# A change to a kernel

A Trainium2 kernel in raw Bass. Each change is traced through the code before it is run; then its result is given, and at the end why.

## The inputs

From the reference program:

~~~python
D_MODEL = 1024
BATCH = 1
SEQ = 1024
DEPTH = 2
N_MIXERS = 2
N_LRU_LAYERS = (DEPTH + N_MIXERS - 1) // N_MIXERS
N_RWKV_LAYERS = DEPTH // N_MIXERS
D_RNN = 1280
LRU_BLOCKS = 10
LRU_BLOCK = D_RNN // LRU_BLOCKS
CONV_WIDTH = 4
LRU_C = 8.0
LRU_MIN_RAD = 0.9
LRU_MAX_RAD = 0.999
RW_HEAD = 64
RW_HEADS = D_MODEL // RW_HEAD
LORA_DECAY = 64
LORA_AAA = 64
LORA_MV = 32
LORA_GATE = 160
N_SHIFT_MIX = 6
RW_GN_EPS = 64e-5
D_FF = ((8 * D_MODEL // 3 + 255) // 256) * 256
D_PLE = 256
RMS_EPS = 1e-6
_first_inputs = first_inputs
_narrow_inputs = first_inputs
DEPTH_2 = 1
CONV_WIDTH_2 = D_MODEL
CONV_SIZE = 31
SSM_WIDTH = D_MODEL // 2
SSM_GROUP = 16
SSM_GROUPS = SSM_WIDTH // SSM_GROUP
SSM_STATE = 64
DT_MIN = 0.001
DT_MAX = 0.1
LN_EPS = 1e-5
IN_SPLITS = (2 * CONV_WIDTH_2, CONV_WIDTH_2, SSM_WIDTH, SSM_WIDTH, D_MODEL, D_MODEL)
IN_WIDTH = sum(IN_SPLITS)
IN_OFFSETS = [int(v) for v in np.cumsum(IN_SPLITS)[:-1]]
_drawn_inputs = setup_inputs
def setup_inputs(seed=0):
    out = dict(first_inputs(seed))
    for name, value in second_inputs(seed + 1).items():
        if name != "x":
            out[name + "_2"] = value
    return out
def setup_inputs(seed=0):
    import zlib
    import numpy as np
    out = dict(_drawn_inputs(seed))
    spreads = {}
    factors = {'conv_b_2': 5.302,
     'conv_ln_gain_2': 3.648,
     'conv_ln_bias_2': 8.0,
     'ssm_lambda_re_2': 64.0,
     'ssm_lambda_im_2': 40.872,
     'ssm_log_dt_2': 44.208,
     'ssm_b_re_2': 57.296,
     'ssm_b_im_2': 58.672,
     'ssm_c_re_2': 58.928,
     'ssm_c_im_2': 56.64,
     'b_ssm_glu_2': 61.1,
     'post_norm_gain_2': 3.592}
    for name, (base, spread) in spreads.items():
        noise = np.random.default_rng([zlib.crc32(name.encode()), seed]).standard_normal(out[name].shape)
        drawn = base * np.exp(spread * noise) if base else spread * noise
        out[name] = jnp.asarray(drawn.astype(out[name].dtype))
    for name, factor in factors.items():
        out[name] = (out[name] * factor).astype(out[name].dtype)
    return out
~~~

## The kernel

This version passes the check below. Parts that the changes do not touch are left out, as marked.

~~~python
import numpy as np
import concourse.bass as bass
from concourse import mybir
from contextlib import ExitStack
P = 128
T = 1024
HALF = 512
D = 1024
DT = D // P
RNN = 1280
RT = RNN // P
FF = 2816
# ... lines 13 to 22 left out
HEAD = 64
# ... lines 24 to 46 left out
    def __init__(self, name, sem, base):
        self.name, self.sem, self.base = name, sem, base
    def at(self, n):
        return self.base + n
    def passed(self, n):
        self.base += n
class Chain:
    def __init__(self, eng, done, start=0):
        self.eng, self.done, self.start, self.n = eng, done, start, 0
# ... lines 56 to 59 left out
def build(nc, A, out, stop=None, start=None):
# ... lines 61 to 64 left out
    with ctx:
# ... lines 66 to 90 left out
            def __init__(self, name, kib, c):
                self.base = (nc.sbuf_base + 31) // 32 * 32
                sb(name, [P, kib * 256], fp32, c)
            def at(self, name, shape, dt, kib):
                return nc.alloc_sbuf_tensor_at(name, shape, dt, offset=self.base + int(kib * 1024))
# ... lines 96 to 112 left out
        H = sb("H", [P, DT, T])
# ... lines 114 to 123 left out
        def after(name, n):
            s = sig(name)
            return s.sem, s.at(n)
        def tick(name, by=1):
            return sig(name).sem, by
        def passed(counts):
            for name, n in counts.items():
                sig(name).passed(n)
        def dram(name, shape):
            return nc.dram_tensor(name, shape, fp32, kind="Internal").ap()
        def pcol(name, i):
            return par[:, ds(COL[name] + i, 1)]
        chain_n = []
        class Flow:
# ... lines 138 to 194 left out
            def lo(self, pl, upto):
# ... lines 196 to 207 left out
            def freed(self, turn):
                return after(f"ps_out_{self.bank_of[turn]}", self.nth[turn] + 1)
# ... lines 210 to 236 left out
            def last(self, pe, ns, xs):
# ... lines 238 to 240 left out
            def passed(self):
                n, j = len(self.strips), len(self.loads)
# ... lines 243 to 249 stand in the diff
                self.turn = self.W.extra()
            def ready(self, k):
# ... lines 252 to 260 stand in the diff
                                         in1=self.xh[:, m, :].bitcast(fp32), op0=ALU.mult, op1=ALU.subtract)\
# ... lines 262 to 268 stand in the diff
                for k in range(DT):
# ... lines 270 to 272 left out
            def tensor_norm(self, pe):
                self.W.enter(pe, self.turn)
                pe.wait_ge(*after("sum_done", (DT - 1) * (self.z + 1)))
# ... lines 276 to 291 left out
        class FeedForward:
            def __init__(self, W, l, X, Z, hid, room, beside=None):
# ... lines 294 to 316 left out
            def emit(self, block, starts, tail=None, ahead=3):
                W, X, Z, first, at_in, at_out = self.W, self.X, self.Z, self.first, self.at_in, self.at_out
# ... lines 319 to 422 left out
                def _(dve):
# ... lines 424 to 447 left out
                    for m in range(DT):
# ... lines 449 to 460 left out
                        dve.tensor_tensor(H[:, m, :], t, H[:, m, :], ALU.add).then_inc(*tick("ple_done"))
# ... lines 462 to 466 left out
            def passed(self):
                passed({"p_in": 16, "p_hi": 1, "p_lo": 1, "hid": FT, "hid_hi": FT, "hid_lo": FT,
                        "gate_act": FT + DT, "ple_done": DT})
        class Fast:
            SLOT = (2, 3, 0, 1, 3, 4, 5)
            TURN = (0, 1, 2, 0, 2, 0, 0)
# ... lines 473 to 490 stand in the diff
                return self.raw[:, k, :, 0:half * P]
            def load(self, sp, q, k):
                if q > 0:
                    if k == 0:
                        sp.wait_ge(*after("q_sum", 4 * q - 1))
                    sp.wait_ge(*after("w_lo", self.units[q - 1][(0, 4, 5, 6)[k]] + 1))
# ... lines 497 to 513 left out
            def sum4(self, dve, q):
# ... lines 515 to 556 left out
            def copy_u(self, act, q, free):
                act.wait_ge(*after("w_mm", self.units[q][3] + 1))
# ... lines 559 to 563 left out
            def passed(self):
                n = len(self.units)
# ... lines 566 to 646 stand in the diff
                w_in, w_out = A[f"ffn_in{l}"], A[f"ffn_out{l}"]
                w_gate, w_proj = A[f"ple_gate{l}"], A[f"ple_proj{l}"]
                self.place, self.group_end = [], []
                for g, (at, half) in enumerate(FAST_GROUPS):
# ... lines 651 to 658 stand in the diff
                    for h in range(2):
# ... lines 660 to 671 left out
            def version(self, q):
                return self.lasts.index(q) + 1 if q in self.lasts else None
            def emit(self, block, tail, ahead=3):
                W, X, Z, fast, lr = self.W, self.X, self.Z, self.fast, self.lr
                at_gate, at_proj, inner, count = self.at_gate, self.at_proj, self.inner, self.count
                cap = at_proj[-1] + ahead
                p, ph, pl_, gate, up, g = self.p, self.ph, self.pl_, self.gate, self.up, self.g
                e, s, hx, lx, units = fast.e, fast.s, fast.hx, fast.lx, fast.units
# ... lines 680 to 687 stand in the diff
                    if q == 0:
# ... lines 689 to 695 left out
                def _(sp):
                    def load_x(v, i):
# ... lines 698 to 701 left out
                            sp.wait_ge(*after("hx_s", 16 * n))
# ... lines 703 to 724 stand in the diff
                    W.load(sp, at_proj[-1])
                @block.tensor
                def _(pe):
# ... lines 728 to 734 stand in the diff
                    Z.side_by_side(pe, at_gate[0])
                    Z.tensor_norm(pe)
# ... lines 737 to 743 left out
                def _(act):
                    def silu(q, z):
                        act.wait_ge(*after("q_g", 2 * q + z + 1))
                        act.activation(g[:, :, z, :], g[:, :, z, :], ACT.Silu).then_inc(*tick("q_silu"))
# ... lines 748 to 756 left out
                    def high(v, i):
# ... lines 758 to 806 stand in the diff
                    act.wait_ge(*after("p_in", 16))
                    act.activation(ph, p, ACT.Copy).then_inc(*tick("p_hi"))
# ... lines 809 to 815 left out
# ... lines 816 to 843 stand in the diff
                @block.vector
                def _(dve):
                    def wide(h):
                        return X.rms[:, h * HALF:(h + 1) * HALF].unsqueeze(1).to_broadcast([P, 2, HALF])
                    def gates(q, h):
                        t = fast.turns[q][1 if h == 0 else 2]
# ... lines 850 to 856 stand in the diff
                        dve.wait_ge(*W.freed(t))
                        dve.tensor_tensor(g[:, :, h, :], g[:, :, h, :], wide(h), ALU.mult).then_inc(*tick("q_g"))
                    def ups(q):
                        dve.wait_ge(*after("q_p", q + 1))
                        for j in range(2):
                            dve.wait_ge(*(after("q_7a", q + 1) if j == 0 else after("w_mm", units[q][5] + 1)))
                            dve.tensor_tensor(s[:, j, :], W.half(fast.turns[q][0], j), s[:, j, :], ALU.add).then_inc(*tick("q_c22"))
# ... lines 864 to 890 left out
                        dve.tensor_tensor(o, o, e[:, :, :], ALU.add).then_inc(*tick("q_c11" if h == 0 else "q_efree"))
                    def add_third(q):
                        o = rows(q, 1, 1)
                        for j in range(2):
                            dve.wait_ge(*(after("q_7a", q + 1) if j == 0 else after("w_mm", units[q][5] + 1)))
                            dve.tensor_tensor(o[:, j, :], W.half(fast.turns[q][0], j), o[:, j, :], ALU.add).then_inc(*tick("q_c22"))
                        dve.wait_ge(*after("q_p", q + 1))
                        dve.wait_ge(*after("q_c22", 2 * q + 2))
                        dve.tensor_tensor(o, o, s[:, :, :], ALU.add).then_inc(*tick("q_sfree"))
                    def add_last(q):
                        t, o = fast.turns[q][0], rows(q, 1, 0)
                        dve.wait_ge(*after("w_mm", units[q][6] + 1))
                        dve.tensor_tensor(o, fast.bank(q, 0), o, ALU.add).then_inc(*W.out(t))
# ... lines 904 to 912 stand in the diff
                            gates(q, 0)
# ... lines 914 to 929 stand in the diff
                            add_third(q)
                        if more:
# ... lines 932 to 934 left out
                        else:
# ... lines 936 to 943 stand in the diff
                    for m in range(DT):
# ... lines 945 to 947 left out
                        Z.scaled(dve, t, at_gate[m]).then_inc(*W.out(W.turn_of[at_gate[m]]))
# ... lines 949 to 952 left out
                        dve.tensor_tensor(H[:, m, :], t, H[:, m, :], ALU.add).then_inc(*tick("ple_done"))
# ... lines 954 to 957 left out
            def passed(self):
# ... lines 959 to 965 stand in the diff
                self.W, self.total, self.square = W, total, square
            def plan(self):
                self.turn = self.W.extra()
            def scalar(self, act, m):
                act.wait_ge(*after("ple_done", m + 1))
                if m >= 2:
                    act.wait_ge(*after("tail_sum", m - 1))
                act.activation(self.total if m == 0 else self.square, H[:, m, :], ACT.Square).then_inc(*tick("tail_sq"))
# ... lines 974 to 990 left out
            def passed(self):
                passed({"tail_sq": DT, "tail_sum": DT - 1, "tail_mean": 1, "tail_r": 1})
        R_, G_ = (dram(f"rwd_{n}", [DT, P, T]) for n in "rg")
        PAIRS = T // (2 * CHUNK)
# ... lines 995 to 1002 left out
        class TimeMixIn:
            MU = {"r": 0, "w": 1, "k": 2, "v": 3, "a": 4, "g": 5}
            def __init__(self, W, xh, xl, tail, pre, stage, early, late):
# ... lines 1006 to 1298 left out
                    def low(z, k, src):
                        dve.wait_ge(*after("tm_hi", DT * z + k + 1))
                        dve.tensor_tensor(xl[:, k, :], src, xh[:, k, :].bitcast(fp32), ALU.subtract).then_inc(*tick("tm_lo"))
# ... lines 1302 to 1421 left out
        def first_layer():
            PART = (5, 5)
            with ExitStack() as c:
# ... lines 1425 to 1429 left out
                rms = at("flow0_rms", [P, 2, T], fp32, 48)
# ... lines 1431 to 1438 left out
                xh, xl = at("flow0_xh", [P, DT, T], r32, 120), at("flow0_xl", [P, DT, T], r32, 152)
                fraw = at("fast0_raw", [P, 6, 2, HALF], fp32, 24)
                fe, fs = at("fast0_e", [P, 2, HALF], fp32, 56), at("fast0_s", [P, 2, HALF], fp32, 60)
                fg = at("fast0_g", [P, 2, 2, HALF], fp32, 64)
                places = [72, 88, 104, 120, 152, 136, 168]
# ... lines 1444 to 1449 stand in the diff
                ph, pl_ = at("ple0_ph", [P, PLE_T, T], r32, 144), at("ple0_pl", [P, PLE_T, T], r32, 152)
                square = at("tail_square", [P, T], fp32, 160)
# ... lines 1452 to 1455 left out
                sq = at("tm_sq", [P, T], fp32, 180.75)
# ... lines 1457 to 1464 left out
                xf, (ta, ti, av, tz), e = rows[0:2], rows[2:6], rms[:, 1, :]
# ... lines 1466 to 1473 stand in the diff
                        at_rec.append(W.strip(A["hawk_in"][RT + n, :, :], DT))
                    if n > 0:
                        gate_turns.append((W.extra(), W.extra()))
                    if n < RT:
                        at_gate.append(W.strip(A["hawk_in"][n, :, :], DT))
                    if n == 0:
# ... lines 1480 to 1486 stand in the diff
                tail.plan()
                M = TimeMixIn(W, zh, zl, tail, (rms[:, 0, :], rms[:, 1, :]), (sq[:, :], st[:, 0, :], st[:, 1, :]),
# ... lines 1489 to 1496 left out
                with nc.Block() as block:
# ... lines 1498 to 1518 left out
                    def _(pe):
# ... lines 1520 to 1528 left out
                        def part(j, count):
# ... lines 1530 to 1553 left out
                    def _(act):
# ... lines 1555 to 1603 left out
                        for m, s in enumerate(at_out[0]):
# ... lines 1605 to 1625 stand in the diff
                        def y_low(n):
# ... lines 1627 to 1629 left out
                            pl.tensor_tensor(ys[n][1], raw_y[n], ys[n][0].bitcast(fp32), ALU.subtract).then_inc(*tick("y_lo"))
# ... lines 1631 to 1635 left out
                        for m, s in enumerate(at_out[0]):
# ... lines 1637 to 1649 stand in the diff
                        b_in = par[:, COL["lru_b_in"] + RT:COL["lru_b_in"] + 2 * RT]
# ... lines 1651 to 1741 left out
                            gate_in(n)
# ... lines 1743 to 1764 stand in the diff
# ... lines 1765 to 1782 left out
        def rwkv_scan(QD, pc, o):
            NC = T // CHUNK
            PAIRS = NC // 2
# ... lines 1786 to 2212 left out
                            dve.tensor_tensor(grown[:, :, :], eight[place(("S", n))], S[:, a, :, :], ALU.add).then_inc(*out(("S", n)))
# ... lines 2214 to 2272 left out
                    def load(k):
                        for name, dst, src in (("bn", self.bn, BN), ("g", self.g, G_)):
                            if k >= 3:
                                sp.wait_ge(*after("ro_gated", k - 2))
                            sp.dma_start(dst[:, k % 3, :], src[k, :, :]).then_inc(*tick(f"ro_{name}_in_{k % 3}", 16))
# ... lines 2278 to 2317 left out
                    def square(k):
                        act.wait_ge(*W.freed(self.sums[k]))
                        if k >= 2:
                            act.wait_ge(*after("ro_var", k - 1))
                        act.activation(self.sq[k % 2], o[:, k, :], ACT.Square).then_inc(*tick("ro_sq"))
# ... lines 2323 to 2332 left out
                    def high(k):
                        act.wait_ge(*after("ro_gated", k + 1))
                        act.activation(self.hi[:, k, :], o[:, k, :], ACT.Copy).then_inc(*tick("ro_hi"))
# ... lines 2336 to 2377 left out
                    def low(k):
                        dve.wait_ge(*after("ro_hi", k + 1))
                        dve.tensor_tensor(self.lo[:, k, :], o[:, k, :], self.hi[:, k, :].bitcast(fp32), ALU.subtract).then_inc(*tick("ro_lo"))
# ... lines 2381 to 2396 left out
            def passed(self):
                passed({n: DT for n in ("ro_sum", "ro_sq", "ro_var", "ro_root", "ro_n", "ro_b", "ro_gated", "ro_hi", "ro_lo")})
                passed({f"ro_{n}_in_{k}": 16 * ((DT - k + 2) // 3) for n in ("bn", "g") for k in range(3)})
        class Tail:
            def __init__(self, W, sums, squares, weight):
                self.W, self.sums, self.squares, self.weight = W, sums, squares, weight
# ... lines 2403 to 2448 left out
            def passed(self):
                passed({"tail_sq": 2 * DT, "tail_sum": 2 * DT - 2, "tail_mean": 2, "tail_r": 2, "tail_g2": 2, "tail_weight": 1})
# ... lines 2451 to 2698 left out
            def passed(self):
                passed({"sp_in": 48, "sp_dt": 1, "sp_angle": 1, "sp_mag": 1, "sp_sin": 2, "sp_chain": self.chain.n})
                passed({n: SU for n in ("sp_va", "sp_bt_mm", "sp_cq", "sp_gd_mm", "sp_gd", "sp_rot")})
                passed({n: 16 * SU for n in ("sp_bt_out", "sp_cq_out", "sp_rot_out", "sp_gd_out")})
# ... lines 2703 to 2806 left out
                    def low(m):
                        dve.wait_ge(*after("x12_hi", m + 1))
                        dve.tensor_tensor(xl[:, m, :], tmp[m % 2], xh[:, m, :].bitcast(fp32), ALU.subtract).then_inc(*tick("x12_lo"))
# ... lines 2810 to 2853 left out
            def passed(self):
                passed({"x12": DT, "x12_hi": DT, "x12_lo": DT, "x_done": DT, "gain": 1, "cu_lead": 1,
                        "taps": (TAPS + 1) * DT})
                passed({f"x_out_{m}": 16 for m in range(DT)})
                passed({f"hy_out_{s}": 4 * len(self.stored) for s in range(4)})
# ... lines 2859 to 2866 left out
                xh, xl = (sb(f"flow1_{n}", [P, DT, T], r32, c) for n in ("xh", "xl"))
# ... lines 2868 to 2870 left out
                gate, up = (sb(f"flow1_{n}", [P, T], fp32, c) for n in ("gate", "up"))
# ... lines 2872 to 3012 left out
                        def silu(k):
                            act.activation(H[:, k, :], H[:, k, :], ACT.Silu, bias=pcol("ln_b2", k)).then_inc(*tick("ln_act"))
# ... lines 3015 to 3250 left out
                        def turned(k):
                            act.wait_ge(*after("pe_ut", k + 1))
                            act.activation(ut[:, 8 * k:8 * k + 8, :].rearrange("p g c -> p (g c)"), flat[1], ACT.Copy).then_inc(*tick("su_t"))
# ... lines 3254 to 3395 left out
    first = [np.where((own == e)[:, None], step(i, t, 1), step(t, i, 1)) for e in range(2)]
# ... lines 3397 to 3415 left out
    first = np.concatenate([v["rw_w1"][0], v["rw_a1"][0], padded(v["rw_g1"][0], D, 2 * P)], 1)
    a["rw_lora1"] = strips(first)
    low, high = padded(v["rw_w2"][0], P, D), np.roll(padded(v["rw_a2"][0], P, D), HEAD, 0)
# ... lines 3419 to 3434 left out
    a["hawk_out"] = strips(v["lru_w_out"][0])
# ... lines 3436 to 3453 left out
~~~

## The check

Each version is built for the chip and then run in the instruction-level simulator with its race detector on. The run must end, and the outputs must be finite and agree with the reference within bounds. A version can fail by a data race, a semaphore race, a deadlock, NaN or inf, wrong values, a read of memory that it has not written, or a refusal by the build. The simulator fills memory that was never written with NaN and refuses most reads of bytes that still belong to an earlier tile.

## Change 1, to the kernel above

~~~diff
--- before.py
+++ after.py
@@ -243,7 +243,7 @@
                 passed({"w_in_0": 16 * ((j + 1) // 2), "w_in_1": 16 * (j // 2), "w_hi": n, "w_lo": n, "w_mm": n})
                 passed({f"ps_out_{a}": n for a, n in enumerate(self.uses)})
         class Operand:
-            def __init__(self, W, z, gain, xh, xl, rms, sq):
+            def __init__(self, W, z, gain, xh, xl, rms, *sq):
                 self.W, self.z, self.gain, self.xh, self.xl, self.rms, self.sq = W, z, gain, xh, xl, rms, sq
                 self.xs = [(xh[:, k, :], xl[:, k, :]) for k in range(DT)]
             def plan_norm(self):
@@ -252,9 +252,10 @@
                 return after("x_lo", DT * self.z + k + 1)
             def scalar(self, act, m):
                 act.activation(self.xh[:, m, :], H[:, m, :], ACT.Identity, scale=pcol(self.gain, m)).then_inc(*tick("x_hi"))
-                if m >= 2:
-                    act.wait_ge(*after("sum_done", (DT - 1) * self.z + m - 1))
-                act.activation(self.rms if m == 0 else self.sq, H[:, m, :], ACT.Square).then_inc(*tick("x_sq"))
+                n = len(self.sq)
+                if m > n:
+                    act.wait_ge(*after("sum_done", (DT - 1) * self.z + m - n))
+                act.activation(self.rms if m == 0 else self.sq[m % n], H[:, m, :], ACT.Square).then_inc(*tick("x_sq"))
             def vector(self, dve, m):
                 dve.wait_ge(*after("x_hi", DT * self.z + m + 1))
                 dve.scalar_tensor_tensor(out=self.xl[:, m, :], in0=H[:, m, :], scalar=pcol(self.gain, m),
@@ -262,7 +263,9 @@
                    .then_inc(*tick("x_lo"))
                 dve.wait_ge(*after("x_sq", DT * self.z + m + 1))
                 if m > 0:
-                    dve.tensor_tensor(self.rms, self.rms, self.sq, ALU.add).then_inc(*tick("sum_done"))
+                    if m > 1:
+                        dve.wait_ge(*after("sum_done", (DT - 1) * self.z + m - 1))
+                    dve.tensor_tensor(self.rms, self.rms, self.sq[m % len(self.sq)], ALU.add).then_inc(*tick("sum_done"))
             def side_by_side(self, pe, n):
                 self.W.begin(pe, n)
                 self.W.begin(pe, n + 1)
@@ -473,18 +476,15 @@
             def __init__(self, W, raw, e, s, hx, lx):
                 self.W, self.raw, self.e, self.s, self.hx, self.lx = W, raw, e, s, hx, lx
                 self.units, self.turns, self.half_of, self.source, self.before = [], [], [], [], None
-            def quad(self, first, second, half, between=None):
+            def quad(self, first, second, half, order=range(7)):
                 W, q = self.W, len(self.units)
                 if q == 0:
                     self.before = W.loads[-1]
                 came = [("q_in_0", 16 * q + 16), ("q_in_1", 16 * q + 16), ("q_sum", 4 * q + 1), ("q_sum", 4 * q + 2),
                         ("q_sum", 4 * q + 4), ("q_sum", 4 * q + 3), ("q_in_3", 16 * q + 16)]
-                self.units.append([W.unit(self.block(k, half).rearrange("p e (k n) -> p e k n", n=P), half, c)
-                                   for k, c in zip(self.SLOT, came)])
-                a, b = W.extra(), W.extra()
-                if between is not None:
-                    between()
-                self.turns.append((a, b, W.extra()))
+                self.units.append({i: W.unit(self.block(self.SLOT[i], half).rearrange("p e (k n) -> p e k n", n=P), half, came[i])
+                                   for i in order})
+                self.turns.append((W.extra(), W.extra(), W.extra()))
                 self.half_of.append(half)
                 self.source.append((first, second))
             def block(self, k, half):
@@ -566,81 +566,87 @@
                 passed({f"q_in_{k}": 16 * n for k in range(4)})
                 passed({"q_sum": 4 * n, "q_x": n, "q_p": n, "q_u": n, "q_c22": 2 * n, "q_7a": n})
         class FastOperand:
-            ORDER = (0, 4, 1, 5, 2, 6, 3, 7)
-            HI = {0: 1, 1: 2, 2: 3, 4: 4, 3: 5}
-            LO = {0: 1, 1: 2, 2: 3}
-            def __init__(self, W, gain, hx, lx, lr, rms, sq):
-                self.W, self.gain, self.hx, self.lx, self.lr, self.rms, self.sq = W, gain, hx, lx, lr, rms, sq
+            HI = {0: (1, 2), 2: (2, 2), 1: (9, 3), 4: (10, 3), 3: (11, 3)}
+            LO = {0: (1, 2), 2: (2, 2), 1: (9, 1)}
+            LATE = {3: 1, 4: 2, 5: 3, 6: 4}
+            def __init__(self, W, gain, hx, lx, lr, tmp, rms, sq):
+                self.W, self.gain, self.hx, self.lx, self.lr, self.tmp, self.rms, self.sq = W, gain, hx, lx, lr, tmp, rms, sq
             def plan_norm(self):
-                self.turn = self.W.extra()
+                self.turn = self.W.extra(self.W.next_bank)
             def ready(self, i, k):
                 if i in self.LO:
-                    return after("y_lo7", 3 * k + self.LO[i])
-                return after("y_lo7", {3: 13, 4: 14, 6: 15, 5: 16}[i])
-            def square(self, act, t, m):
-                if t >= 2:
-                    act.wait_ge(*after("y_sum", t - 1))
-                act.activation(self.rms if t == 0 else self.sq, H[:, m, :], ACT.Square).then_inc(*tick("y_sq"))
+                    return after("n_lo", self.LO[i][0] + self.LO[i][1] * k)
+                return after("n_late", self.LATE[i])
+            def square(self, act, m):
+                if m >= 2:
+                    act.wait_ge(*after("n_sum", m - 1))
+                act.activation(self.rms if m == 0 else self.sq, H[:, m, :], ACT.Square).then_inc(*tick("n_sq"))
             def part(self, act, i, j):
                 m, h = {0: (j, 0), 1: (j + 4, 0), 4: (j + 4, 1)}[i]
                 act.activation(self.lr[i][:, j, :], H[:, m, h * HALF:(h + 1) * HALF], ACT.Identity, scale=pcol(self.gain, m))\
-                   .then_inc(*tick("y_raw"))
+                   .then_inc(*tick("n_raw"))
             def high(self, act, i, j):
-                if i in (0, 1, 4):
-                    act.wait_ge(*after("y_raw", 3 * j + {0: 1, 1: 2, 4: 3}[i]))
-                else:
-                    act.wait_ge(*after("y_t", 2 * j + i - 1))
-                act.activation(self.hx[i][:, j, :], self.lr[i][:, j, :], ACT.Copy).then_inc(*tick("y_hi7"))
+                act.wait_ge(*{0: after("n_raw", j + 1), 1: after("n_raw", 2 * j + 5), 4: after("n_raw", 2 * j + 6),
+                              2: after("n_t", j + 1), 3: after("n_t", 2 * j + 6)}[i])
+                act.activation(self.hx[i][:, j, :], self.lr[i][:, j, :], ACT.Copy).then_inc(*tick("n_hi"))
             def high_whole(self, act, i):
-                act.wait_ge(*after("y_t", 12 if i == 6 else 16))
-                act.activation(self.hx[i][:, :, :], self.lr[i][:, :, :], ACT.Copy).then_inc(*tick("y_hi7"))
-            def sum(self, dve, t):
-                if t > 0:
-                    dve.wait_ge(*after("y_sq", t + 1))
-                    if t > 1:
-                        dve.wait_ge(*after("y_sum", t - 1))
-                    dve.tensor_tensor(self.rms, self.rms, self.sq, ALU.add).then_inc(*tick("y_sum"))
-            def turned(self, dve, i, j):
-                m, h, of = {2: (j, 1, 0), 3: (j + 4, 1, 2), 6: (j + 4, 0, 3), 5: (j, 1, 4)}[i]
-                if i == 2:
-                    dve.wait_ge(*after("y_raw", 3 * j + 1))
-                elif i == 3:
-                    dve.wait_ge(*after("y_t", 2 * j + 1))
-                elif i == 6:
-                    dve.wait_ge(*after("y_t", 2 * j + 2))
-                else:
-                    dve.wait_ge(*after("y_raw", 3 * j + 3))
-                dve.scalar_tensor_tensor(out=self.lr[i][:, j, :], in0=H[:, m, h * HALF:(h + 1) * HALF], scalar=pcol(self.gain, m),
-                                         in1=self.lr[of][:, j, :], op0=ALU.mult, op1=ALU.subtract).then_inc(*tick("y_t"))
+                act.wait_ge(*after("n_t", 16 if i == 6 else 20))
+                act.activation(self.hx[i][:, :, :], self.lr[i][:, :, :], ACT.Copy).then_inc(*tick("n_hi"))
+            def sum(self, dve, m):
+                if m > 0:
+                    dve.wait_ge(*after("n_sq", m + 1))
+                    if m > 1:
+                        dve.wait_ge(*after("n_sum", m - 1))
+                    dve.tensor_tensor(self.rms, self.rms, self.sq, ALU.add).then_inc(*tick("n_sum"))
+            def less(self, dve, out, m, h, x):
+                dve.scalar_tensor_tensor(out=out, in0=H[:, m, h * HALF:(h + 1) * HALF], scalar=pcol(self.gain, m),
+                                         in1=x, op0=ALU.mult, op1=ALU.subtract).then_inc(*tick("n_t"))
+            def turned_first(self, dve, j):
+                dve.wait_ge(*after("n_raw", j + 1))
+                self.less(dve, self.lr[2][:, j, :], j, 1, self.lr[0][:, j, :])
+            def turned_second(self, dve, j):
+                dve.wait_ge(*after("n_raw", 2 * j + 6))
+                if j > 0:
+                    dve.wait_ge(*after("n_t", 2 * j + 4))
+                self.less(dve, self.tmp, j, 1, self.lr[4][:, j, :])
+                dve.wait_ge(*after("n_t", 2 * j + 5))
+                self.less(dve, self.lr[3][:, j, :], j, 0, self.tmp)
+            def turned_late(self, dve, i):
+                dve.wait_ge(*after("n_t", 12))
+                for j in range(4):
+                    if i == 6:
+                        self.less(dve, self.lr[6][:, j, :], j + 4, 0, self.lr[3][:, j, :])
+                    else:
+                        self.less(dve, self.lr[5][:, j, :], j, 1, self.lr[4][:, j, :])
             def low(self, pl, i, j):
-                pl.wait_ge(*after("y_hi7", 5 * j + self.HI[i]))
-                if i != 1:
-                    pl.wait_ge(*after("y_t", 2 * j + (1 if i == 0 else 2)))
+                pl.wait_ge(*after("n_hi", self.HI[i][0] + self.HI[i][1] * j))
+                if i == 0:
+                    pl.wait_ge(*after("n_t", j + 1))
                 pl.tensor_tensor(self.lx[i][:, j, :], self.lr[i][:, j, :], self.hx[i][:, j, :].bitcast(fp32), ALU.subtract)\
-                  .then_inc(*tick("y_lo7"))
-            def low_whole(self, pl, i):
-                pl.wait_ge(*after("y_hi7", {3: 20, 4: 20, 6: 21, 5: 22}[i]))
+                  .then_inc(*tick("n_lo"))
+            def low_late(self, dve, i):
+                dve.wait_ge(*after("n_hi", {3: 20, 4: 20, 6: 21, 5: 22}[i]))
                 if i in (3, 4):
-                    pl.wait_ge(*after("y_t", 12 if i == 3 else 16))
-                pl.tensor_tensor(self.lx[i][:, :, :], self.lr[i][:, :, :], self.hx[i][:, :, :].bitcast(fp32), ALU.subtract)\
-                  .then_inc(*tick("y_lo7"))
+                    dve.wait_ge(*after("n_t", 16 if i == 3 else 20))
+                dve.tensor_tensor(self.lx[i][:, :, :], self.lr[i][:, :, :], self.hx[i][:, :, :].bitcast(fp32), ALU.subtract)\
+                   .then_inc(*tick("n_late"))
             def tensor_norm(self, pe):
                 self.W.enter(pe, self.turn)
-                pe.wait_ge(*after("y_sum", DT - 1))
+                pe.wait_ge(*after("n_sum", DT - 1))
                 for h in range(2):
                     mm = pe.matmul(self.W.half(self.turn, h), mean, self.rms[:, h * HALF:(h + 1) * HALF], start=True, stop=True)
-                mm.then_inc(*tick("y_norm"))
+                mm.then_inc(*tick("n_norm"))
             def scalar_norm(self, act):
-                act.wait_ge(*after("y_norm", 1))
+                act.wait_ge(*after("n_norm", 1))
                 act.activation(self.rms, self.W.flat(self.turn), ACT.Ln, bias=eps[:, 0:1]).then_inc(*self.W.out(self.turn))
                 act.wait_ge(*self.W.freed(self.turn))
-                act.activation(self.rms, self.rms, ACT.Exp, scale=-0.5).then_inc(*tick("y_rms"))
+                act.activation(self.rms, self.rms, ACT.Exp, scale=-0.5).then_inc(*tick("n_rms"))
             def passed(self):
-                passed({"y_sq": DT, "y_sum": DT - 1, "y_raw": 12, "y_t": 16, "y_hi7": 22, "y_lo7": 16, "y_norm": 1, "y_rms": 1})
+                passed({"n_sq": DT, "n_sum": DT - 1, "n_raw": 12, "n_t": 20, "n_hi": 22, "n_lo": 12, "n_late": 4,
+                        "n_norm": 1, "n_rms": 1})
         HX = dram("ffn_x", [len(FAST_GROUPS), 7, P, 4, HALF])
         class FastFeed:
-            LOW = {0: ("d", 1), 2: ("d", 2), 4: ("d", 3), 1: ("p", 1), 3: ("p", 2), 5: ("p", 3), 6: ("p", 4)}
-            LOWS = {"d": 3, "p": 4}
+            FIRST = (0, 2, 1, 3, 4, 5, 6)
             def __init__(self, W, l, fast, X, Z, lr, room):
                 self.W, self.l, self.fast, self.X, self.Z, self.lr = W, l, fast, X, Z, lr
                 self.p, self.ph, self.pl_, self.gate, self.up, self.g = room
@@ -651,8 +657,11 @@
                     for j in range(half):
                         i = at + j
                         self.place.append((g, j))
+                        first = g == j == 0
                         fast.quad(w_in[i:i + half + 1:half, :, :], w_in[FT + i:FT + i + half + 1:half, :, :], DT // 2,
-                                  X.plan_norm if g == j == 0 else None)
+                                  self.FIRST if first else range(7))
+                        if first:
+                            X.plan_norm()
                     self.group_end.append(len(self.place))
                 self.inner = len(self.place)
                 for at, half in FAST_GROUPS:
@@ -680,8 +689,7 @@
                 mix = (gate, up)
                 ps_ = [(ph[:, k, :], pl_[:, k, :]) for k in range(PLE_T)]
                 def low_done(v, i):
-                    eng, n = self.LOW[i]
-                    return after(f"x7_lo_{eng}", self.LOWS[eng] * (v - 1) + n)
+                    return after("x7_lo", 7 * (v - 1) + i + 1)
                 def part(t, v, i):
                     return t[i][:, 0:FAST_GROUPS[v - 1][1], :]
                 def e_free(q):
@@ -703,22 +711,20 @@
                         sp.wait_ge(*after("w_mm", units[self.lasts[v - 1]][i] + 1))
                         sp.dma_start(part(lr, v, i), HX[v - 1, i, :, 0:FAST_GROUPS[v - 1][1], :]).then_inc(*tick(f"x7_in_{i}", 16))
                     for q in range(count):
-                        v = self.version(q)
-                        for k in range(2):
-                            if q + 1 < count:
-                                fast.load(sp, q + 1, k)
+                        v, more = self.version(q), q + 1 < count
+                        if more:
+                            fast.load(sp, q + 1, 0)
                         if v is not None:
                             load_x(v, 0)
                             load_x(v, 1)
-                        if q + 1 < count:
-                            fast.load(sp, q + 1, 2)
+                        for k in range(1, 4):
+                            if more:
+                                fast.load(sp, q + 1, k)
+                            if v is not None:
+                                load_x(v, k + 1)
                         if v is not None:
-                            load_x(v, 2)
-                        if q + 1 < count:
-                            fast.load(sp, q + 1, 3)
-                        if v is not None:
-                            for i in range(3, 7):
-                                load_x(v, i)
+                            load_x(v, 5)
+                            load_x(v, 6)
                     W.load(sp, at_gate[1])
                     sp.wait_ge(*after("w_mm", units[-1][5] + 1))
                     sp.dma_start(p, A["pT"][self.l]).then_inc(*tick("p_in", 16))
@@ -728,7 +734,7 @@
                     for q in range(count):
                         v = self.version(q - 1)
                         ready = X.ready if q == 0 else None if v is None else lambda i, k, v=v: low_done(v, i)
-                        for i in range(7):
+                        for i in units[q]:
                             fast.product(pe, q, i, ready)
                             if q == 0 and i == 1:
                                 X.tensor_norm(pe)
@@ -758,49 +764,53 @@
                         act.wait_ge(*after(f"x7_in_{i}", 16 * v))
                         act.activation(part(hx, v, i), part(lr, v, i), ACT.Copy).then_inc(*tick("x7_hi"))
                     for q in range(count):
-                        v, old = self.version(q), self.version(q - 1)
+                        v, old, last = self.version(q), self.version(q - 1), q == count - 1
                         fast.copy_x(act, q, e_free(q))
                         W.hi(act, units[q][3])
                         if q == 0:
                             X.high_whole(act, 6)
                             X.high_whole(act, 5)
+                        if old is not None:
+                            high(old, 5)
+                        if last:
+                            act.wait_ge(*W.freed(fast.turns[q - 1][0]))
+                            Z.scalar(act, 0)
+                            Z.scalar(act, 1)
+                        W.hi(act, units[q][4])
+                        if q == 0:
                             X.scalar_norm(act)
                         if old is not None:
-                            high(old, 5)
-                        W.hi(act, units[q][4])
-                        if old is not None:
                             high(old, 6)
+                        if last:
+                            Z.scalar(act, 2)
+                            Z.scalar(act, 3)
+                        if v is not None:
+                            high(v, 0)
+                        if q < inner:
+                            silu(q, 0)
                         fast.copy_p(act, q, s_free(q))
                         W.hi(act, units[q][5])
-                        if q < inner:
-                            silu(q, 0)
                         if v is not None:
-                            high(v, 0)
+                            high(v, 1)
                         fast.copy_u(act, q, W.freed(fast.turns[q][1]) if q < inner else after("q_c11", q - inner + 1))
                         W.hi(act, units[q][6])
                         if v is not None:
-                            high(v, 1)
-                        if q == count - 1:
-                            act.wait_ge(*W.freed(fast.turns[q - 1][0]))
-                            for m in range(4):
-                                Z.scalar(act, m)
+                            high(v, 2)
                         W.hi(act, units[q][6] + 1)
                         if q < inner:
                             silu(q, 1)
                         if v is not None:
-                            high(v, 2)
-                        if q == count - 1:
+                            high(v, 3)
+                        W.hi(act, units[q][6] + 2)
+                        if last:
                             act.wait_ge(*after("q_efree", count - inner))
                             Z.scalar(act, 4)
                             Z.scalar(act, 5)
-                        W.hi(act, units[q][6] + 2)
                         if v is not None:
-                            high(v, 3)
+                            high(v, 4)
                         W.hi(act, units[q][6] + 3)
                         if q < inner:
                             stored(q)
-                        if v is not None:
-                            high(v, 4)
                     act.wait_ge(*W.freed(fast.turns[-1][0]))
                     Z.scalar(act, 6)
                     Z.scalar(act, 7)
@@ -816,28 +826,7 @@
                     tail.scalar(act, DT - 1)
                 @block.gpsimd
                 def _(pl):
-                    def low(v, i):
-                        pl.wait_ge(*after("x7_hi", 7 * (v - 1) + i + 1))
-                        pl.tensor_tensor(part(lx, v, i), part(lr, v, i), part(hx, v, i).bitcast(fp32), ALU.subtract)\
-                          .then_inc(*tick("x7_lo_p"))
-                    for i in (3, 4, 6, 5):
-                        X.low_whole(pl, i)
-                        W.lo(pl, units[0][{3: 2, 4: 3, 6: 3, 5: 3}[i]])
-                    for q in range(count):
-                        v, old = self.version(q), self.version(q - 1)
-                        W.lo(pl, units[q][3])
-                        if old is not None:
-                            low(old, 5)
-                        W.lo(pl, units[q][4])
-                        if old is not None:
-                            low(old, 6)
-                        W.lo(pl, units[q][6])
-                        if v is not None:
-                            low(v, 1)
-                        W.lo(pl, units[q][6] + 2)
-                        if v is not None:
-                            low(v, 3)
-                        W.lo(pl, units[q][6] + 3)
+                    W.lo(pl, units[-1][6] + 3)
                     pl.wait_ge(*after("p_hi", 1))
                     pl.tensor_tensor(pl_, p, ph.bitcast(fp32), ALU.subtract).then_inc(*tick("p_lo"))
                     W.lo(pl, cap)
@@ -850,7 +839,7 @@
                         dve.wait_ge(*after("w_mm", units[q][1 if h == 0 else 4] + 1))
                         dve.wait_ge(*after("q_x" if h == 0 else "q_u", q + 1))
                         if q == 0 and h == 0:
-                            dve.wait_ge(*after("y_rms", 1))
+                            dve.wait_ge(*after("n_rms", 1))
                         if q > 0 and h == 0:
                             dve.wait_ge(*after("hx_g", 32 * q))
                         dve.tensor_tensor(g[:, :, h, :], fast.bank(q, 1 if h == 0 else 2), e[:, :, :], ALU.add).then_inc(*W.out(t))
@@ -904,9 +893,19 @@
                     def low(v, i):
                         dve.wait_ge(*after("x7_hi", 7 * (v - 1) + i + 1))
                         dve.tensor_tensor(part(lx, v, i), part(lr, v, i), part(hx, v, i).bitcast(fp32), ALU.subtract)\
-                           .then_inc(*tick("x7_lo_d"))
+                           .then_inc(*tick("x7_lo"))
+                    for i in (6, 3, 5, 4):
+                        if i in (5, 6):
+                            X.turned_late(dve, i)
+                        else:
+                            X.low_late(dve, i)
+                    fast.sum4(dve, 0)
+                    X.low_late(dve, 5)
+                    X.low_late(dve, 6)
                     for q in range(count):
                         v, old, more = self.version(q), self.version(q - 1), q + 1 < count
+                        if old is not None:
+                            low(old, 3)
                         if q > 0:
                             fast.sum4(dve, q)
                         if q < inner:
@@ -914,16 +913,21 @@
                         else:
                             add_first(q, 0)
                         if old is not None:
-                            low(old, 4)
+                            for i in range(4, 7):
+                                low(old, i)
+                        if v is not None:
+                            low(v, 0)
+                            low(v, 1)
+                        if not more:
+                            dve.wait_ge(*after("w_mm", units[q][2] + 1))
+                            for m in range(4):
+                                Z.vector(dve, m)
                         if q < inner:
                             gates(q, 1)
                         else:
                             add_first(q, 1)
                         if v is not None:
-                            low(v, 0)
-                        if q == count - 1:
-                            for m in range(4):
-                                Z.vector(dve, m)
+                            low(v, 2)
                         if q < inner:
                             ups(q)
                         else:
@@ -936,8 +940,6 @@
                             add_last(q)
                         if more:
                             fast.sum2(dve, q + 1)
-                        if v is not None:
-                            low(v, 2)
                     for m in range(4, DT):
                         Z.vector(dve, m)
                     Z.vector_norm(dve)
@@ -959,7 +961,7 @@
                 n, out = self.inner, self.count - self.inner
                 passed({"p_in": 16, "p_hi": 1, "p_lo": 1, "gate_act": DT, "ple_done": DT, "q_g": 2 * n, "q_silu": 2 * n,
                         "q_v": n, "q_h": 2 * n, "q_t": 4 * n, "hx_g": 32 * n, "hx_e": 16 * n, "hx_s": 16 * n,
-                        "q_c11": out, "q_efree": out, "q_sfree": out, "x7_hi": 21, "x7_lo_d": 9, "x7_lo_p": 12})
+                        "q_c11": out, "q_efree": out, "q_sfree": out, "x7_hi": 21, "x7_lo": 21})
                 passed({f"x7_in_{i}": 48 for i in range(7)})
         class SquareSum:
             def __init__(self, W, total, square):
@@ -1444,6 +1446,7 @@
                 fh = [at(f"fast0_xh{i}", [P, 4, HALF], r32, k) for i, k in enumerate(places)]
                 fl = [at(f"fast0_xl{i}", [P, 4, HALF], r32, k + 8) for i, k in enumerate(places)]
                 fr = [at(f"fast0_xr{i}", [P, 4, HALF], fp32, k + 8) for i, k in enumerate(places)]
+                ftmp = at("fast0_tmp", [P, HALF], fp32, 184)
                 zh, zl = at("ple0_xh", [P, DT, T], r32, 72), at("ple0_xl", [P, DT, T], r32, 104)
                 gate, up = at("ple0_gate", [P, T], fp32, 64), at("ple0_up", [P, T], fp32, 68)
                 p = at("ple0_p", [P, PLE_T, T], fp32, 136)
@@ -1466,8 +1469,8 @@
                 gates = (gate_ring[:, 0, :], gate_ring[:, 1, :])
                 W = Flow()
                 X = Operand(W, 0, "norm_mix0", xh, xl, rms[:, 0, :], rms[:, 1, :])
-                Y = FastOperand(W, "norm_ffn0", fh, fl, fr, rms[:, 0, :], rms[:, 1, :])
-                Z = Operand(W, 1, "norm_ple0", zh, zl, rms[:, 0, :], up[:, :])
+                Y = FastOperand(W, "norm_ffn0", fh, fl, fr, ftmp[:, :], rms[:, 0, :], rms[:, 1, :])
+                Z = Operand(W, 1, "norm_ple0", zh, zl, rms[:, 0, :], up[:, :], gate[:, :], rms[:, 1, :])
                 at_rec, at_gate, gate_turns, at_out = [], [], [], []
                 for n in range(RT + 1):
                     if n < RT:
@@ -1480,7 +1483,7 @@
                         X.plan_norm()
                 for j in range(2):
                     first = sum(PART[:j]) * P
-                    at_out.append([W.strip(A["hawk_out"][m, :, first:first + PART[j] * P], PART[j]) for m in (range(DT), Y.ORDER)[j]])
+                    at_out.append([W.strip(A["hawk_out"][m, :, first:first + PART[j] * P], PART[j]) for m in range(DT)])
                 fast = Fast(W, fraw, fe, fs, fh, fl)
                 F = FastFeed(W, 0, fast, Y, Z, fr, (p[:, :, :], ph[:, :, :], pl_[:, :, :], gate[:, :], up[:, :], fg))
                 tail = SquareSum(W, rms[:, 1, :], square[:, :])
@@ -1605,21 +1608,21 @@
                             W.hi(act, s + 3)
                             if m < 5:
                                 y_high(5 + m)
-                        for t, (m, s) in enumerate(zip(Y.ORDER, at_out[1])):
+                        for m, s in enumerate(at_out[1]):
                             W.hi(act, s + 3)
                             act.wait_ge(*W.freed(W.turn_of[s]))
-                            if t % 2 == 0:
+                            if m < 4:
                                 Y.part(act, 0, m)
-                                Y.square(act, t, m)
                                 Y.high(act, 0, m)
+                                Y.square(act, m)
+                                Y.high(act, 2, m)
                             else:
                                 j = m - 4
                                 Y.part(act, 1, j)
                                 Y.part(act, 4, j)
                                 Y.high(act, 1, j)
-                                Y.high(act, 2, j)
                                 Y.high(act, 4, j)
-                                Y.square(act, t, m)
+                                Y.square(act, m)
                                 Y.high(act, 3, j)
                     @block.gpsimd
                     def _(pl):
@@ -1637,13 +1640,13 @@
                             W.lo(pl, s + 3)
                             if m < 5:
                                 y_low(5 + m)
-                        for t, (m, s) in enumerate(zip(Y.ORDER, at_out[1])):
-                            W.lo(pl, min(s + 3, fast.units[0][1]))
-                            if t % 2 == 0:
+                        for m, s in enumerate(at_out[1]):
+                            W.lo(pl, s + 3)
+                            if m < 4:
                                 Y.low(pl, 0, m)
+                                Y.low(pl, 2, m)
                             else:
                                 Y.low(pl, 1, m - 4)
-                                Y.low(pl, 2, m - 4)
                     @block.vector
                     def _(dve):
                         lam = par[:, COL["lru_lambda"]:COL["lru_lambda"] + RT]
@@ -1743,22 +1746,18 @@
                         recur(RT - 1)
                         for m, s in enumerate(at_out[0]):
                             add(0, m, s)
-                        for t, (m, s) in enumerate(zip(Y.ORDER, at_out[1])):
+                        for m, s in enumerate(at_out[1]):
                             add(1, m, s)
                             dve.wait_ge(*W.freed(W.turn_of[s]))
-                            if t % 2 == 0:
-                                Y.turned(dve, 2, m)
+                            if m < 4:
+                                Y.turned_first(dve, m)
                             else:
-                                Y.turned(dve, 3, m - 4)
-                            Y.sum(dve, t)
-                            if t == 5:
+                                Y.turned_second(dve, m - 4)
+                            Y.sum(dve, m)
+                            if m == 5:
                                 fast.sum1(dve, 0)
                                 fast.sum2(dve, 0)
                         dve.wait_ge(*after("w_mm", at_out[1][-1] + 1))
-                        for i in (6, 5):
-                            for j in range(4):
-                                Y.turned(dve, i, j)
-                        fast.sum4(dve, 0)
                     F.emit(block, tail, 0)
                     @block.vector
                     def _(dve):
~~~

### Trace

1. Hunks in order.
- `Operand`: `*sq` ring, new waits on `sum_done`.
- `Fast.quad`: units become a dict in `order`; three `W.extra()` in a row.
- `FastOperand`: semaphores `n_*` replace `y_*`, a `tmp` row, `plan_norm` on `W.next_bank`.
- `FastFeed`: first quad in order 0,2,1,3..6; `plan_norm` after it; one `x7_lo` on the vector queue; SP loads interleaved; scalar queue reordered; GpSimd reduced to `W.lo`.
- Vector queue: late pieces, then `sum4`, `low` and `Z.vector` moved.
- `first_layer`: `ftmp` at 184 KiB, Z gets a ring of `up`, `gate`, `rms[:,1]`; `at_out[1]` runs m=0..7 and the three queues follow.

2. `Operand` ring. With n=1, m=2 waits for `sum_done` base+1, as before. With n=3, m=0 writes `rms`; m=1,2,3 write `sq[1]`, `sq[2]`, `sq[0]` for the first time. m=4 rewrites `sq[1]` and waits for `7z+1`, which is the sum of m=1; m=7 waits for `7z+4`, the sum of m=4. Each reuse is closed by `m - n`. The vector's new wait `m - 1` is met by its own earlier add.

3. Do the `n_raw`, `n_hi`, `n_t` counts match issue order?
- `n_raw`: m<4 gives j+1; m=4+j gives 2j+5 (part 1) and 2j+6 (part 4); the last is 12. `high` uses these numbers.
- `n_hi`: m<4 issues 0 then 2: 2j+1, 2j+2. m≥4 issues 1,4,3: 9+3j, 10+3j, 11+3j, ending at 20; `high_whole` 6 and 5 make 21, 22. `HI` agrees.
- `n_t`: `turned_first` 1..4; `turned_second` 2j+5 (tmp) and 2j+6 (lr3), to 12; late 6 gives 13..16, late 5 gives 17..20. `high_whole` waits 16 and 20.
- `n_lo`: 2k+1, 2k+2, 9+k, to 12. `n_late`: calls run 3,4,5,6, matching `LATE`.
The `passed` totals 12, 20, 22, 12, 4 agree.

4. lx[i] and lr[i] share bytes (`k + 8`), so each low overwrites its source. lr0 is read by `turned_first`: `low(0)` waits for `n_t` j+1. lr3 is read by late 6: `low_late(3)` waits 16. lr4 is read by late 5 and `turned_second`: `low_late(4)` waits 20. lr1 and lr2 have only the scalar copy as reader, covered by `n_hi`. `tmp` at j>0 waits for 2j+4, its previous reader. These hazards are ordered.

5. Can the new first quad block? In the `at_out[1]` loop the scalar queue issues `W.hi(s+3)`: m=5,6,7 give units 0,2,1. Unit 2 needs `q_sum` 1, from `sum1` at vector m=5. That vector step needs `n_raw` 8 and `n_sq` 6, both issued in scalar step m=5, ahead of the m=6 `W.hi`. No cycle. The scalar then waits in `W.hi` for unit 3 (`q_sum` 2, also m=5), then `n_t` 16 and 20, which the vector issues before `sum4`; its `low_late(3)` and `(4)` between need only `n_hi` 20, issued at scalar m=7. `W.hi` of unit 4 needs `q_sum` 4, from `sum4` before `low_late(5)`. Progress holds.

6. The w_mm order: strips are created in dict order and the PE runs `for i in units[q]`, so counts rise in issue order; waits name `units[q][i]+1`, not positions. `units[q][6]` is still last, so `+1..+3` still mean the next three strips. The first three `W.extra()` turns have earlier users m=4,5,6 and the norm's has m=7 if banks cycle in four; how `extra` takes a bank is left out. `tensor_norm` follows product 1, now third, and `scalar_norm` follows the units that do not need it; only `gates(0,0)` waits for `n_rms`.

7. Reloaded versions. Scalar issues `high` 0..4 at q and 5,6 at q+1; vector issues `low` 0,1,2 at q and 3,4..6 at q+1: both match `7(v-1)+i+1`. Vector `low(v,1)` stands before `gates(q,1)`; its `high(v,1)` precedes `copy_u`, and follows `copy_p`, which in an inner quad stands behind `silu(q,0)`, fed by the earlier `gates(q,0)`. Vector `low(v,2)` needs `high(v,2)`, issued after `W.hi(units[q][6])` and before `silu(q,1)`. On SP, `load_x(v,2)` follows load k=1, which waits on `w_lo` of unit 4; its hi was issued earlier. `high(v,4)` needs load k=3, so `w_lo` of unit 6, whose hi also precedes. No cycle appears.

8. GpSimd's removed waits: the old X and x7 lows carried their `n_t` and `x7_hi` waits with them to the vector. `W.lo(pl, units[-1][6] + 3)` stays paced by its own waits, whose lines are left out.

9. Early Z at the last q. `zh[0..3]` covers 72..88 KiB, that is hx0 and lx0; `copy_x` has read product 0's bank first, though its wait line is left out. `zl[0..3]` covers 104..120, hx2 and lx2; `dve.wait_ge(*after("w_mm", units[q][2] + 1))` closes it. `rms[:,0]` was last read by `wide` in inner quads. `gate` and `up` lie over `fg` (64..72); the last `fg` stores belong to inner quads, and the loads of version 3 come after the stores of its group. The PLE later writes `gate` on the vector queue after `Z.vector`'s reads. The vector's Z block needs scalar Z 0..3, issued before `copy_p`; `copy_u` needs `q_c11`, given by `add_first(q,0)` beforehand. Z 4 waits for `q_efree`, from `add_first(q,1)`, which follows `copy_u`. It ends.

10. `ftmp` occupies 184..186 KiB. It is written at m=4..7, at m=4..6 while the PE may still read the second five y blocks. Pieces 0-4 had been written in this phase before too, and pieces 5,6 still stand behind `w_mm` of `at_out[1][-1]`. X's `xl` ends at 184 and `tm_sq` spans 180.75..184.75 in a later phase. Where the y rows lie and how large the room is are left out, so no overlap can be shown. Legality: fp32 SBUF operands on the vector engine, as in its neighbours.

11. Weighing: counts, aliases and queue orders all close on printed lines. The riskiest new access is `ftmp`, with its neighbours unseen; among the visible ones it is the early `zl[0..3]`, closed by the wait on `units[q][2]`. The forecast is that the version passes.

Verdict before the run: it passes the check (chance of passing: 73 in 100).

### Result

The version passed the check. It also gave the right result on a Trainium2 chip.

## Why change 1 passed

A near version failed with a data race:

~~~text
RaceCondition: Single-core race (core 0)
READ(flow0_rms_225) without proper synchronization with prior op WRITE(flow0_rms_225) which is DVE instruction #496, but this READ is only synchronized with DVE instructions through #492.
Prior Instruction I-8717 : DVE TensorTensor wait:S[signal37]>=11 out=[dt.float32@flow0_rms_225_set:[[2048, 128], [1, 1024]]] in=[dt.float32@flow0_rms_225_set:[[2048, 128], [1, 1024]], dt.float32@ple0_gate_267_set:[[1024, 128], [1, 1024]]] op=AluOpType.add  update:S[signal23]++1
[cut]
~~~

From that version to this one:

~~~diff
--- before.py
+++ after.py
@@ -264,4 +264,6 @@
                 dve.wait_ge(*after("x_sq", DT * self.z + m + 1))
                 if m > 0:
+                    if m > 1:
+                        dve.wait_ge(*after("sum_done", (DT - 1) * self.z + m - 1))
                     dve.tensor_tensor(self.rms, self.rms, self.sq[m % len(self.sq)], ALU.add).then_inc(*tick("sum_done"))
             def side_by_side(self, pe, n):
~~~

The riskiest place is the running sum in `Operand.vector`: each `self.rms, self.rms, self.sq[...]` add reads what the previous add wrote, on the same queue.

With one square buffer the scalar's wait ordered this indirectly. Square m waited for `sum_done` m−1, and add m waited for square m through `x_sq`. Z now has three buffers. In `Operand.scalar` squares 1 to 3 wait for no sum, and square m>3 waits only for sum m−3, so at m=2, for one, `x_sq` no longer proves add m−1 finished. The added line, `dve.wait_ge(*after("sum_done", (DT - 1) * self.z + m - 1))` under `if m > 1`, supplies that order.

The near version lacks just those two lines. Its message names the earlier write, DVE #496: an add into `flow0_rms` that also reads `ple0_gate`. That is `sq[1]`, so m is 1, 4 or 7. The reader is not named; likely it is the next add, m=2 after m=1.

The rule is from the Trainium skill's VectorE page: the DRAIN does not make a same-engine read-after-write safe. That page also says one intervening DVE op removed the staleness measured. Here the `x_lo` instruction stands between two adds, so harm on a chip from the near version is not shown (not run).

The trace in hindsight. The forecast was right. Step 2 decided it, but only in part: it checked reuse of the ring and said the new wait "is met by its own earlier add". That is true as to progress, yet it does not say that the wait is needed, because a ring of three breaks the old order through `x_sq`. The closing step named `ftmp` and `zl[0..3]` as the riskiest accesses and not this sum.

The recounted totals (`n_raw` 12, `n_t` 20, `n_hi` 22, `n_lo` 12, `n_late` 4) hold.

Steps 6, 8, 9 and 10 rested partly on left-out lines: how `extra` takes a bank, `W.lo`, the wait in `copy_x`, and what lies near 184 KiB. The pass shows no fault there in the simulator; the chip run gave the right result.

To carry over. When a single scratch buffer becomes a ring, check whether its reuse wait was also what ordered an accumulator's successive read-modify-writes on one VectorE queue, and look for an explicit wait that replaces it.
